# A change to a kernel

A Trainium2 kernel in Tile. Each change is traced through the code before it is run; then its result is given, and at the end why.

## The inputs

From the reference program:

~~~python
D_MODEL = 1024
BATCH = 1
SEQ = 256
DEPTH = 1
HEAD_DIM = 64
MOBA_HEADS = 8
DSA_HEADS = 8
N_HEADS = MOBA_HEADS + DSA_HEADS
MIX_WIDTH = N_HEADS * HEAD_DIM
MOBA_WIDTH = MOBA_HEADS * HEAD_DIM
DSA_WIDTH = DSA_HEADS * HEAD_DIM
MOBA_BLOCK = 256
MOBA_TOPK = 3
IDX_HEADS = 4
IDX_DIM = 64
DSA_TOPK_MAX = 256
N_BUCKETS = 32
MAX_DISTANCE = 4096
PEER_HEADS = 8
PEER_NKEYS = 128
PEER_EXPERTS = PEER_NKEYS * PEER_NKEYS
PEER_DKEY = 256
PEER_TOPK = 16
Q_CHUNK = 128
T_CHUNK = 128
EPS = 1e-6
PROJ_SIZES = (MOBA_WIDTH, MOBA_WIDTH, MOBA_WIDTH, DSA_WIDTH, DSA_WIDTH, DSA_WIDTH,
              IDX_HEADS * IDX_DIM, IDX_DIM, IDX_HEADS)
PROJ_WIDTH = 3 * MOBA_WIDTH + 3 * DSA_WIDTH + IDX_HEADS * IDX_DIM + IDX_DIM + IDX_HEADS
DEPTH_2 = 2
N_MIXERS = 2
ROPE_THETA = 10000.0
NORM_EPS = 1e-6
Q_BLOCK = 128
NSA_Q_HEADS = D_MODEL // HEAD_DIM
NSA_KV_HEADS = 4
NSA_GROUP = NSA_Q_HEADS // NSA_KV_HEADS
CMP_BLOCK = 32
CMP_STRIDE = 16
CMP_HIDDEN = 4 * HEAD_DIM
SEL_BLOCK = 64
def setup_inputs(seed=0):
    out = dict(first_inputs(seed))
    for name, value in second_inputs(seed + 1).items():
        if name != "x":
            out[name + "_2"] = value
    return out
def setup_inputs(seed=0):
    import zlib
    import numpy as np
    out = dict(_drawn_inputs(seed))
    spreads = {}
    factors = {'norm_attn': 7.068,
     'norm_ffn': 6.368,
     'norm_final': 7.559,
     'nsa_phi_b1_2': 44.17,
     'nsa_phi_b2_2': 41.144,
     'swa_sinks_2': 12.721,
     'ada_b_2': 3.611,
     'norm_g_2': 2.931,
     'nsa_cmp_pe_2': 4.271}
    for name, (base, spread) in spreads.items():
        noise = np.random.default_rng([zlib.crc32(name.encode()), seed]).standard_normal(out[name].shape)
        drawn = base * np.exp(spread * noise) if base else spread * noise
        out[name] = __import__('jax').numpy.asarray(drawn.astype(out[name].dtype))
    for name, factor in factors.items():
        out[name] = (out[name] * factor).astype(out[name].dtype)
    return out
~~~

## The kernel

This version passes the check below. Parts that the changes do not touch are left out, as marked.

~~~python
from collections import deque
import numpy as np
import concourse.bass as bass
from concourse import mybir
from concourse._compat import with_exitstack
F32 = mybir.dt.float32
F32R = mybir.dt.float32r
BF = mybir.dt.bfloat16
I32 = mybir.dt.int32
U32 = mybir.dt.uint32
AF = mybir.ActivationFunctionType
OP = mybir.AluOpType
AX = mybir.AxisListType.X
# ... lines 14 to 26 stand in the diff
        at[name] = (n, n + w)
        n += w
    return at, n
CC, C_N = _cols(_C)
PC, P_N = _cols(_P)
PAIRS = [(0, 1, 16), (1, 2, 8), (2, 4, 5), (4, 8, 3), (8, 16, 1)]
# ... lines 33 to 39 stand in the diff
    ring = ctx.enter_context(tc.tile_pool(name="ring", bufs=1))
    psum = ctx.enter_context(tc.tile_pool(name="psum", bufs=1, space=bass.MemoryType.PSUM))
    dram = ctx.enter_context(tc.tile_pool(name="dram", bufs=1, space=bass.MemoryType.DRAM))
# ... lines 43 to 46 left out
    hhi = perm.tile([128, KC, T], F32R, name="hhi")
    hlo = perm.tile([128, KC, T], F32R, name="hlo")
    ahi = perm.tile([128, 2, T], F32R, name="ahi")
    alo = perm.tile([128, 2, T], F32R, name="alo")
    idx_t = perm.tile([128, 2, T], BF, name="idx_t")
    g_t = perm.tile([128, T], F32, name="g_t")
    cres = perm.tile([128, 256], F32, name="cres")
# ... lines 54 to 59 stand in the diff
    wraw = perm.tile([128, RAW, 1024], F32, name="wraw")
    ident, ones_m = cres[:, 0:128], cres[:, 128:256]
    act = big.rearrange("p (i t) -> p i t", t=T)
    def view(v, *shape):
        if len(shape) == 2:
            v = v.rearrange("p (a b) -> p a b", a=shape[0])
        elif len(shape) == 3:
            v = v.rearrange("p (a b c) -> p a b c", a=shape[0], b=shape[1])
        elif len(shape) == 4:
            v = v.rearrange("p (a b c d) -> p a b c d", a=shape[0], b=shape[1], c=shape[2])
        return v
    class Arena:
        def __init__(self, start=0, end=NE * T):
            self.at, self.end = start, end
        def __call__(self, *shape):
            n = int(np.prod(shape))
            n += n % 2
            v = big[:, self.at:self.at + n]
            self.at += n
            assert self.at <= self.end, self.at
            return view(v[:, :int(np.prod(shape))], *shape)
        def many(self, count, *shape):
            return [self(*shape) for _ in range(count)]
    def ff(v):
        return v.bitcast(F32)
    def flat(v):
        return v.rearrange("p a b -> p (a b)")
    def P(name, lo=0, n=None):
        a, b = PC[name]
        return prmt[:, a + lo:b if n is None else a + lo + n]
    def const(dst, name, rows=128):
        a, b = CC[name]
        SP.dma_start(dst, cst[0:rows, a:b])
    class Ring:
        def __init__(self, views):
            self.v, self.i = list(views), 0
        def __call__(self):
            self.i += 1
            return self.v[(self.i - 1) % len(self.v)]
    def bank(tag):
        return psum.tile([128, 512], F32, name=f"ps_{tag}", tag=tag, bufs=1 if tag in "yz" else 2)
    bg, credit = deque(), [0.0]
    def later(cost, fn):
        bg.append((cost, fn))
    def tick(us):
        credit[0] = min(credit[0] + us, us)
        while bg and credit[0] > 0:
            cost, fn = bg.popleft()
            credit[0] -= cost
            fn()
    def drain(left=0):
        while len(bg) > left:
            bg.popleft()[1]()
    fills = deque()
    def fill(n=1):
        for _ in range(n):
            if fills:
                fills.popleft()()
# ... lines 118 to 120 left out
    def blocks(ap):
        return [ap[i] for i in range(ap.shape[0])]
    def mlp_plan(l):
        u, d = blocks(mup[l]), blocks(mdown[l])
        r = [u[0]]
        for i in range(32):
            r += u[i + 1:i + 2] + [d[i]]
        return r
# ... lines 129 to 150 stand in the diff
            self.loaded = self.done = self.used = 0
            self.parts = {}
        def load(self):
            while self.loaded < len(plan):
                i = self.loaded - RAW
                if i >= 0 and (self.used <= i if isinstance(plan[i], tuple) else self.done <= i):
                    return
                src = plan[self.loaded]
                SP.dma_start(wraw[:, self.loaded % RAW], src[1] if isinstance(src, tuple) else src)
                self.loaded += 1
        def split(self, upto):
            while self.done < min(upto, len(plan)):
# ... lines 163 to 168 left out
                else:
                    hi = ring.tile([128, 1024], F32R, name="whi", tag="whi", bufs=3)
                    lo = ring.tile([128, 1024], F32R, name="wlo", tag="wlo", bufs=3)
# ... lines 172 to 176 left out
        def get(self, raw=False):
            assert raw == isinstance(plan[self.used], tuple), self.used
            self.split(self.used + 3)
            self.used += 1
            return self.parts.pop(self.used - 1)
    ws = Stream()
    def lin(ps):
        w = []
        def part(q):
            if q == 0:
                w.extend(ws.get())
            hi, lo = w
# ... lines 189 to 194 left out
    def lin_pair_q(done, n=2):
        b = []
        def ps(i):
            if not b:
                b.append(bank("mm"))
            return b[0][:, i * T:(i + 1) * T]
        for i in range(n):
# ... lines 202 to 209 stand in the diff
            tick(us)
        return b
    def lin_tok_q(dst):
        b = []
        def part(g):
            if g == 0:
                b.extend(bank("mm") for _ in range(2))
            hi, lo = ws.get()
# ... lines 218 to 233 left out
    class Acc:
        def __init__(self):
            self.b = [bank("a"), bank("a"), bank("y"), bank("z")]
        def out(self, d):
            return self.b[d // 2][:, (d % 2) * T:(d % 2 + 1) * T]
        def add(self, ah, al, first, last):
            hi, lo = ws.get()
            for d in range(8):
                c, o = slice(d * 128, (d + 1) * 128), self.out(d)
                PE.matmul(o, hi[:, c], ah, start=first and d % 2 == 0, stop=False, skip_group_check=True)
                PE.matmul(o, hi[:, c], al, start=False, stop=False, skip_group_check=True)
                PE.matmul(o, lo[:, c], ah, start=False, stop=last, skip_group_check=True)
    split_i = [0]
    def split_act(a):
        i = split_i[0] % 2
        split_i[0] += 1
        ACT.activation(ahi[:, i], a, AF.Copy)
# ... lines 251 to 263 stand in the diff
                          start=(k == 0), stop=(k == KC - 1), skip_group_check=True)
            self.i += 1
# ... lines 266 to 278 stand in the diff
            self.tmp, self.tmp2 = ar(T), ar(T)
        def start(self, tag="s"):
            self.ps = bank(tag)[:, 0:T]
        def add(self, src, k, n=KC):
            s = self.sq()
            ACT.activation(s, src, AF.Square)
# ... lines 285 to 310 stand in the diff
            PE.matmul(b, j["q"][:, 128:256], flat(j["kz"]), start=True, stop=True)
        def soft(self, j):
# ... lines 313 to 315 left out
            ps = [[a[:, e * 128:(e + 1) * 128], b[:, e * 256:(e + 1) * 256]] for e in range(2)]
# ... lines 317 to 348 left out
        def evac(self, j, e):
            if e == 0:
                DVE.tensor_copy(j["pt"][:, e], j["b"][e][:, 0:384])
            else:
                ACT.activation(j["pt"][:, e], j["b"][e][:, 0:384], AF.Copy)
        def pv(self, j):
# ... lines 355 to 358 left out
            yb, pt, fresh = j["y"][0], j["pt"], j["first"] and "pre" not in j
            for i, q in ((0, slice(0, 256)), (1, slice(128, 256))):
                for e in range(2):
# ... lines 362 to 368 stand in the diff
            fill(fills[0])
            if self.j1:
# ... lines 371 to 373 left out
            elif self.j1:
                self.evac(self.j1, 1)
            if self.j1:
# ... lines 377 to 402 stand in the diff
        const(oh[0:32], "onehot", 32)
        const(flip, "flip")
        const(cm, "causal")
        b = bank("s")
        PE.matmul(b[0:16, 0:T], P("relT")[0:32], oh[0:32], start=True, stop=True)
        ACT.activation(nbr[:, 0:T], b[0:16, 0:T], AF.Copy)
        POOL.memset(nbr[:, T:384], BIG)
# ... lines 410 to 457 stand in the diff
        for jp in range(2):
            s = bank("s")[:, 0:2 * kn]
            PE.matmul(s, iq[:, jp, tt * 128:tt * 128 + 128], ikz[:, :, 0:kn], start=True, stop=True)
# ... lines 461 to 465 left out
    def idx_round(tt, i):
        o, src, dst = QT[tt], wk[i % 2], wk[(i + 1) % 2]
# ... lines 468 to 471 left out
    for tt in range(2):
        idx_scores(tt)
        for i in range(8):
            later((0.45, 0.85)[tt], lambda tt=tt, i=i: idx_round(tt, i))
    flush()
    at = Attn(ar)
    q_ring, k_ring = Ring(ar.many(2, T)), Ring(ar.many(2, 2, T))
    for v in k_ring.v:
        POOL.memset(v, 0.0)
    nbs_ring = Ring(ar.many(2, 2, 384))
    ready = deque()
    def evac_qk(b):
        q, kz = q_ring(), k_ring()
        ACT.activation(q, b[:, T:2 * T], AF.Copy, scale=-0.125)
        for e in range(2):
            r = slice(e * 64, e * 64 + 64)
            ACT.activation(kz[r, e], b[r, 0:T], AF.Copy)
        ready.append((q, kz))
    def t5_job(p):
# ... lines 491 to 493 left out
        def nbs():
# ... lines 495 to 498 left out
            for e in range(2):
                for i in range(2):
                    POOL.tensor_tensor(t[:, e, QT[i]], r[e][i], selp[:, QT[i]], op=OP.add)
            return [(t[:, e, QT[0]], t[:, e, QT[1]]) for e in range(2)]
# ... lines 503 to 514 stand in the diff
            fills.extend([a.step, a.step] + rest + [a.step, a.step])
        else:
            fills.extend([a.step] * 4)
        if p % 4 == 3:
            fills.extend([a.evac, a.turn])
# ... lines 520 to 525 stand in the diff
        tick(1.2)
    at.push()
    at.push()
# ... lines 529 to 538 stand in the diff
                                         op0=OP.mult, op1=OP.add)
# ... lines 540 to 552 stand in the diff
    const(io, "iota")
    DVE.tensor_copy(iota, io)
    qt_ring, s_ring, s2_ring = Ring(ar.many(2, 2, T)), Ring(ar.many(3, 4, 128)), Ring(ar.many(2, 128))
    top, idx, idxf = ar(2, 8, 2, 16), ar(2, 8, 2, 16).bitcast(U32), ar(2, 8, 2, 16)
    cand, gs, pos = ar(2, 8, NCAND), ar(2, 8, 16), ar(2, 8, 16).bitcast(U32)
    pf, ra, rb, step = (ar(2, 8, 16) for _ in range(4))
# ... lines 559 to 568 left out
        for tt in range(2):
            for p in range(2):
                later(1.15, lambda tt=tt, p=p: one(tt, p))
    def scores_of(h, qt):
        b = view(bank("a"), 4, 128)
        for tt in range(2):
            for p in range(2):
                PE.matmul(b[:, 2 * tt + p], qt[:, p, tt * 128:tt * 128 + 128], sk[:, 2 * h + p], start=True, stop=True)
        drain(4)
        s = s_ring()
        ACT.activation(s, b, AF.Copy)
# ... lines 580 to 586 stand in the diff
            scores_of(*prev)
        prev = (h, qt)
# ... lines 589 to 649 left out
    for tt in range(2):
        later(2.0, lambda tt=tt: candidates(tt))
        for h in range(8):
            later(0.85, lambda tt=tt, h=h: best(tt, h))
        later(0.3, lambda tt=tt: softmax_a(tt))
    for tt in range(2):
        later(0.5, lambda tt=tt: softmax_b(tt))
    ranks()
    for tt in range(2):
        for p in range(2):
            pick(tt, p)
        later(0.3, lambda tt=tt: turn(tt))
    def up_block(us=0):
        b = bank("mm")[:, 0:T]
        for i, f in enumerate(lin(lambda: b)):
            f()
            if us:
                tick(us / 4)
        return b
    for i in range(N1):
        ACT.activation(act[:, i], up_block(1.45), AF.Gelu)
    drain()
# ... lines 672 to 686 left out
    def gate_apply(oj, og, ts):
        b = view(bank("s"), 4, 128)
        for k in range(4):
            PE.matmul(b[:, k], ff(oj[:, k]), og[:, k], start=True, stop=True)
# ... lines 691 to 697 stand in the diff
        cur = gate_group(t0)
# ... lines 699 to 713 stand in the diff
        cur, nxt = nxt, (split_act(act[:, i + 1]) if i + 1 < NE else None)
        acc.add(*cur, first=(i == 0), last=(i == NE - 1))
        if N1 + i < NE:
# ... lines 717 to 809 stand in the diff
            b = bank("a")[:, 0:T]
            PE.matmul(b, rot, src, start=True, stop=True)
            u, v = tr(), t1()
            DVE.tensor_tensor(u, src, cos, op=OP.mult)
            DVE.tensor_tensor(v, b, sin, op=OP.mult)
            if isinstance(dst, tuple):
                for e in range(2):
                    r = slice(e * 64, e * 64 + 64)
                    DVE.tensor_tensor(dst[e][r], u[r], v[r], op=OP.add)
# ... lines 819 to 844 stand in the diff
    hid, hb, kccz, vbd = ar(2, 2, 60), ar(4), ar(2, 2, 15), ar(2, 2, 128)
    pc, cs = ar(2, 4, 32), ar(3, 2, 4)
# ... lines 847 to 852 left out
    def to_blocks(i, r):
        for c in range(2):
            for e in range(2):
                src = r[e * 64:e * 64 + 64, c]
# ... lines 857 to 868 left out
            DVE.tensor_tensor(hb[:, j], b[:, c, 60:61], P("phi_b1", 2 * i + c, 1), op=OP.add)
# ... lines 870 to 879 left out
    def token_v():
        b = view(bank("a"), 4, 128)
        for g in range(4):
            for s in range(2):
# ... lines 884 to 887 left out
                DVE.tensor_tensor(vbd[o:o + 15, g // 2, s, (g % 2) * 64:(g % 2) * 64 + 64], b[o:o + 15, g, 0:64],
                                  P("b2v")[o:o + 15], op=OP.add)
    def evac_raw(b, scale=1.0):
# ... lines 891 to 897 stand in the diff
    drain()
    to_blocks(1, r)
    to_blocks(0, ropd)
    for dst in (ksz, kwz):
# ... lines 902 to 909 stand in the diff
    fill()
    token_v()
# ... lines 912 to 916 left out
    def compressed(n):
        b = bank("s")[:, 0:120].rearrange("p (t s n) -> p t s n", t=2, s=4)
        for tt in range(2):
# ... lines 920 to 922 left out
        for tt in range(2):
# ... lines 924 to 929 left out
        DVE.tensor_reduce(nm, dd, axis=AX, op=OP.min)
        DVE.tensor_tensor(df, df, per_head(nm), op=OP.subtract)
        ACT.activation(dd, dd, AF.Exp, scale=-1.0)
        DVE.tensor_reduce(dn, dd, axis=AX, op=OP.add)
        DVE.reciprocal(sc, dn)
        DVE.tensor_tensor(sc, sc, gt[:, :, 0, 4 * n:4 * n + 4], op=OP.mult)
        DVE.tensor_tensor(pc.rearrange("p t s n -> p (t s) n")[:, :, 0:15], df, per_head(sc), op=OP.mult)
    def compressed_t(n):
        b = bank("a")
# ... lines 939 to 945 stand in the diff
        def pre(b):
            PE.matmul(b[:, 0:T], vbd[:, c, m % 2], pct[:, m // 2], start=True, stop=False, skip_group_check=True)
        r = []
        for br, kz in ((1, ksz), (2, kwz)):
            o = (br - 1) * 256 + c * 128
            j = dict(q=qr[:, m], kz=kz[:, c], nb=cm_nb, m=m, y=yb, first=(br == 1), last=(br == 2),
                     v=[[vt[:, i, o + e * 64:o + e * 64 + 64] for i in range(2)] for e in range(2)],
                     gate=gt[:, :, br, 2 * m:2 * m + 2].rearrange("p t e -> p e t"))
# ... lines 954 to 964 left out
    flush()
    for n in range(4):
# ... lines 967 to 972 stand in the diff
        at.push(jobs[0], (1, 1))
        compressed_t(n)
        for j in jobs[1:]:
            at.push(j, (1, 1))
# ... lines 977 to 982 stand in the diff
    if dump:
        dump("x2", x)
    mlp(0)
    if dump:
        dump("x3", x)
    ar = Arena(base)
    rope = make_rope(ar)
    sw, nsink = ar(T), ar(16)
    const(sw, "window")
    DVE.tensor_scalar(nsink, P("sinks"), -1.0, None, op0=OP.mult)
# ... lines 993 to 999 stand in the diff
        for tt in range(2):
            PE.transpose(b[:, tt * 128:tt * 128 + 128], r[:, 1, tt * 128:tt * 128 + 128], ident)
        ACT.activation(flat(vt), b[:, 0:T], AF.Copy)
    later(1.0, swa_kv)
    at = Attn(ar)
# ... lines 1005 to 1011 left out
    fill()
    drain()
    flush()
    for n in range(4):
# ... lines 1016 to 1033 stand in the diff
    def put(name, v):
        a, b = CC[name]
        c[:v.shape[0], a:b] = v
# ... lines 1037 to 1042 left out
    rot = np.zeros((128, 128), f)
# ... lines 1044 to 1056 left out
    inv = (f(1.0) / (f(10000.0) ** (np.arange(0, 64, 2, dtype=f) / f(64)))).astype(f)
# ... lines 1058 to 1066 left out
def _feat(w):
    n = w.shape[1] // 128
    return np.ascontiguousarray(w.reshape(8, 128, n, 128).transpose(2, 1, 0, 3)).reshape(n, 128, 1024)
# ... lines 1070 to 1075 left out
def _layout(i):
# ... lines 1077 to 1079 left out
    def put(name, v):
        a, b = PC[name]
        prm[:v.shape[0], a:b] = v
# ... lines 1083 to 1091 left out
    put("b2k", np.tile(i["nsa_phi_b2_2"][0, 0], 2)[:, None])
    put("b2v", np.tile(i["nsa_phi_b2_2"][0, 1][None], (128, 1)))
    pe = i["nsa_cmp_pe_2"][0]
    put("pe", np.concatenate([_vec(pe[0].reshape(-1)), _vec(pe[1].reshape(-1))], 1))
# ... lines 1096 to 1105 stand in the diff
        order += [win[:, 2048 + 128 * p:2176 + 128 * p], win[:, 1536 + 128 * p:1664 + 128 * p]]
# ... lines 1107 to 1113 stand in the diff
    phi2 = i["nsa_phi_w2_2"][0].reshape(2, 2, 128, 64).transpose(0, 2, 1, 3)
    r = {
        "cst": _constants(), "prm": prm,
        "x_in": np.ascontiguousarray(i["x"][0].T.reshape(8, 128, 256).transpose(1, 0, 2)),
# ... lines 1118 to 1121 left out
        "win_v": np.concatenate([_tokw(win[:, 1024:1536]), _tokw(win[:, 2560:3072])]),
        "wout1": _feat(i["w_out"][0]),
        "wq": _feat(i["peer_wq"][0]),
# ... lines 1125 to 1133 stand in the diff
        "sin_f": _feat(np.concatenate([swi[:, 1024:1280], swi[:, cols(slot16)]], 1)),
        "sout": _feat(i["swa_w_out_2"][0][cols(slot16)]),
        "mup": np.stack([_feat(i["mlp_w_up_2"][l]) for l in range(2)]),
# ... lines 1137 to 1139 left out
def kernel(**inputs):
# ... lines 1141 to 1144 left out
    arrays, args = {}, []
    for name, a in _layout(inputs).items():
        arrays[f"{name}_dram"] = a = np.ascontiguousarray(a)
        args.append(nc.dram_tensor(f"{name}_dram", a.shape, mybir.dt.from_np(a.dtype), kind="ExternalInput").ap())
# ... lines 1149 to 1154 left out
~~~

## The check

Each version is built for the chip and then run in the instruction-level simulator with its race detector on. The run must end, and the outputs must be finite and agree with the reference within bounds. A version can fail by a data race, a semaphore race, a deadlock, NaN or inf, wrong values, a read of memory that it has not written, or a refusal by the build. The simulator fills memory that was never written with NaN and refuses most reads of bytes that still belong to an earlier tile. Tile gives a tile its slot at its first write; tiles of one tag take their slots in the order in which the code first writes them, while other ready work may be reordered; a deadlock over slots is found when the kernel is built.

## Change 1, to the kernel above

~~~diff
--- before.py
+++ after.py
@@ -14,13 +14,13 @@
 T, KC = 256, 8
 BIG, HUGE, EPS = 1e30, 3e38, 1e-6
 NE = 128
+LN_EXP = "natural_log_exp_and_others"
 RAW = 3
 N1 = 48
 _C = [("ident", 128), ("ones", 128), ("iota", 128), ("rot", 128), ("causal", 256), ("window", 256),
       ("cmp", 30), ("valid", 1), ("inv", 1), ("onehot", 256), ("flip", 128), ("pick", 4)]
 _P = [("c", 8), ("c2", 8), ("b_ada", 48), ("b_ada2", 96), ("n_attn", 8), ("n_ffn", 8), ("n_fin", 8),
-      ("ng2", 64), ("phi_b1", 4), ("b2k", 1), ("b2v", 64), ("pe", 32), ("sinks", 16), ("iw", 32),
-      ("relT", 16)]
+      ("ng2", 64), ("phi_b1", 4), ("b2k", 1), ("b2v", 64), ("pe", 32), ("sinks", 16), ("relT", 16)]
 def _cols(spec):
     at, n = {}, 0
     for name, w in spec:
@@ -33,7 +33,7 @@
 NCAND = sum((b - a) * n for a, b, n in PAIRS)
 @with_exitstack
 def two_blocks_kernel(ctx, tc, cst, prm, x_in, pos_in, ada1, ada2, win_f, win_v, wout1, wq, subk, pu, pv,
-                      nin_f, nin_v, ngate, phi1, phi2, nout, sin_f, sout, mup, mdown, out, dump=None):
+                      nin_f, nin_v, phi1, phi2, nout, sin_f, sout, mup, mdown, out, dump=None):
     nc = tc.nc
     PE, ACT, DVE, POOL, SP = nc.tensor, nc.scalar, nc.vector, nc.gpsimd, nc.sync
     perm = ctx.enter_context(tc.tile_pool(name="perm", bufs=1))
@@ -54,6 +54,7 @@
     iota = perm.tile([128, 128], BF, name="iota")
     mods = perm.tile([128, 3, 48], F32, name="mods")
     aux = perm.tile([128, 64], F32, name="aux")
+    eps = perm.tile([128, 1], F32, name="eps")
     prmt = perm.tile([128, P_N], F32, name="prmt")
     pick4 = perm.tile([128, 4], F32, name="pick4")
     rows = perm.tile([128, 512], F32, name="rows")
@@ -129,22 +130,16 @@
     def ada_plan(ap, s):
         return [("raw", ap[s, i]) for i in range(16)]
     fw, vw = blocks(win_f), blocks(win_v)
-    plan = ada_plan(ada1, 0) + fw[0:3] + vw[0:4] + fw[3:5]
-    more = ada_plan(ada1, 1) + ada_plan(ada1, 2)
-    for p in range(8):
-        plan += vw[4:8] if p == 3 else []
-        for i in range(2):
-            plan += fw[2 * p + 5 + i:2 * p + 6 + i] + more[4 * p + 2 * i:4 * p + 2 * i + 2]
+    plan = fw[0:3] + vw[0:4] + fw[3:11] + vw[4:8] + fw[11:]
     plan += blocks(wout1) + blocks(wq)
     bu, bv = blocks(pu), blocks(pv)
     plan += bu[:N1]
-    for l in range(2):
-        for i in range(3):
-            plan += ada_plan(ada2[l], i)
+    for i in range(3):
+        plan += ada_plan(ada2[0], i)
     for i in range(NE):
         plan += [bv[i]] + bu[N1 + i:N1 + i + 1]
     fw, vw = blocks(nin_f), blocks(nin_v)
-    plan += fw[0:8] + vw + fw[8:16] + blocks(nout) + mlp_plan(0)
+    plan += fw[0:9] + vw + fw[9:17] + blocks(nout) + mlp_plan(0)
     plan += blocks(sin_f) + blocks(sout) + mlp_plan(1)
     class Stream:
         def __init__(self):
@@ -202,8 +197,20 @@
             fills.extend(lin(lambda i=i: ps(i)))
         last = fills.pop()
         fills.append(lambda: (last(), done(b[0])))
-    def lin_pair(n=2, us=1.3):
+    def lin_pair(n=2, us=1.3, outer=False):
         b = bank("mm")
+        if outer:
+            w = [ws.get() for _ in range(n)]
+            for k in range(KC):
+                for i, (hi, lo) in enumerate(w):
+                    o, c = b[:, i * T:(i + 1) * T], slice(k * 128, (k + 1) * 128)
+                    last = k == KC - 1
+                    PE.matmul(o, hi[:, c], hhi[:, k], start=(k == 0 and i == 0), stop=False, skip_group_check=True)
+                    PE.matmul(o, hi[:, c], hlo[:, k], start=False, stop=False, skip_group_check=True)
+                    PE.matmul(o, lo[:, c], hhi[:, k], start=False, stop=last, skip_group_check=True)
+                if k % 2:
+                    tick(us * n / 4)
+            return b
         for i in range(n):
             for f in lin(lambda: b[:, i * T:(i + 1) * T]):
                 f()
@@ -251,13 +258,24 @@
         DVE.tensor_tensor(alo[:, i], a, ff(ahi[:, i]), op=OP.subtract)
         return ahi[:, i], alo[:, i]
     class Ada:
-        def __init__(self, l, s, cnd, bias):
+        def __init__(self, l, s, cnd, bias, src=None, slots=None, ahead=4, on=SP):
             self.m, self.cnd, self.b, self.i = mods[:, l, 16 * s:16 * s + 16], cnd, bias, 0
+            self.src, self.slots, self.ahead, self.on, self.w = src, slots, ahead, on, deque()
+        def load(self):
+            while len(self.w) < self.ahead and self.i + len(self.w) < 16:
+                w = self.slots()
+                self.on.dma_start(w, self.src[self.i + len(self.w)])
+                self.w.append(w)
+        def get(self):
+            if self.slots is None:
+                return ws.get(raw=True)
+            self.load()
+            return self.w.popleft()
         def step(self):
             k, half = divmod(self.i, 2)
             if self.i == 0:
                 self.ps = bank("z")
-            w = ws.get(raw=True)
+            w = self.get()
             for c in range(2):
                 r = (2 * half + c) * 32
                 PE.matmul(self.ps[r:r + 32], self.cnd[:, k:k + 1].to_broadcast([128, 32]), w[:, c * 512:(c + 1) * 512],
@@ -266,13 +284,31 @@
         def evac(self):
             ACT.activation(rows, self.ps, AF.Copy)
         def turn(self):
-            ps = bank("z")
+            ps = bank("s")
             for a in range(4):
                 PE.matmul(ps[:, 0:16].rearrange("p (c a) -> p a c", a=4)[:, a], rows[:, a * 128:(a + 1) * 128],
                           pick4, start=True, stop=True)
             DVE.tensor_tensor(self.m, ps[:, 0:16], self.b, op=OP.add)
         def steps(self):
             return [self.step] * 16 + [self.evac, self.turn]
+    class AdaV(Ada):
+        def __init__(self, *args, acc, **kw):
+            super().__init__(*args, **kw)
+            self.acc = acc
+        def step(self):
+            k, half = divmod(self.i, 2)
+            w, a, c = self.get(), self.acc[:, half * 1024:(half + 1) * 1024], self.cnd[:, k:k + 1]
+            if k == 0:
+                DVE.tensor_scalar(a, w, c, None, op0=OP.mult)
+            else:
+                DVE.scalar_tensor_tensor(a, w, c, a, op0=OP.mult, op1=OP.add)
+            self.i += 1
+        def evac(self):
+            ps = bank("s")
+            for c in range(4):
+                PE.matmul(ps[32 * c:32 * c + 32], ones_m[:, 0:32], self.acc[:, c * 512:(c + 1) * 512],
+                          start=True, stop=True, skip_group_check=True)
+            ACT.activation(rows, ps, AF.Copy, scale=1024.0)
     class Norm:
         def __init__(self, ar):
             self.sq = Ring(ar.many(4, T))
@@ -285,26 +321,29 @@
             PE.matmul(self.ps, ones_m, s, start=(k == 0), stop=(k == n - 1))
         def finish(self, dst, scale=1.0):
             v, t = self.tmp, self.tmp2
+            ACT.activation(dst, self.ps, AF.Ln, bias=eps, scale=scale)
             DVE.tensor_scalar(v, self.ps, scale, EPS, op0=OP.mult, op1=OP.add)
-            DVE.reciprocal(dst, v)
-            ACT.activation(dst, dst, AF.Sqrt)
+            ACT.activation(dst, dst, AF.Exp, scale=-0.5)
             DVE.tensor_tensor(t, dst, dst, op=OP.mult)
-            DVE.tensor_tensor(t, t, v, op=OP.mult)
-            DVE.tensor_scalar(t, t, -0.5, 1.5, op0=OP.mult, op1=OP.add)
-            DVE.tensor_tensor(dst, dst, t, op=OP.mult)
-    def make_h(nrm, r, a, b, keep):
+            DVE.scalar_tensor_tensor(t, t, -0.5, v, op0=OP.mult, op1=OP.mult)
+            DVE.scalar_tensor_tensor(dst, t, 1.5, dst, op0=OP.add, op1=OP.mult)
+    def make_h(nrm, r, b):
+        t = [nrm.sq(), None]
+        DVE.tensor_tensor(t[0], y[:, 0], r, op=OP.mult)
         for k in range(KC):
-            f, t = (y[:, k] if keep else nrm.sq()), nrm.sq()
-            DVE.tensor_tensor(t, x[:, k], r, op=OP.mult)
-            ACT.activation(f, t, AF.Identity, bias=b[:, k:k + 1], scale=a[:, k:k + 1])
-            ACT.activation(hhi[:, k], f, AF.Copy)
-            DVE.tensor_tensor(hlo[:, k], f, ff(hhi[:, k]), op=OP.subtract)
+            if k + 1 < KC:
+                t[(k + 1) % 2] = nrm.sq()
+                DVE.tensor_tensor(t[(k + 1) % 2], y[:, k + 1], r, op=OP.mult)
+            u, c = t[k % 2], b[:, k:k + 1]
+            ACT.activation(hhi[:, k], u, AF.Identity, bias=c)
+            DVE.scalar_tensor_tensor(hlo[:, k], u, c, ff(hhi[:, k]), op0=OP.add, op1=OP.subtract)
     def scale1p(dst, m, g):
         DVE.scalar_tensor_tensor(dst, m, 1.0, g, op0=OP.add, op1=OP.mult)
     class Attn:
         def __init__(self, ar):
             self.p, self.pt, self.st = Ring(ar.many(3, 2, 384)), Ring(ar.many(2, 2, 384)), Ring(ar.many(4, 16))
             self.j1 = self.j2 = None
+            self.direct, self.kept = False, 0
         def scores(self, j):
             a, b = j["s"] = bank("s"), bank("s")
             PE.matmul(a[:, 0:256], j["q"][:, 0:128], j["kz"][:, :, 0:128], start=True, stop=True)
@@ -362,7 +401,17 @@
                     PE.matmul(yb[e * 64:e * 64 + 64, q], j["v"][e][i], pt[:, e, i * 256:384 if i else 256],
                               start=fresh and i == 0, stop=j["last"] and i == 1, skip_group_check=True)
             if j["last"]:
-                ACT.activation(y[:, j["m"]], yb[:, 0:T], AF.Copy)
+                k = j["m"]
+                if self.direct:
+                    ACT.activation(hhi[:, k], yb[:, 0:T], AF.Copy)
+                    DVE.tensor_tensor(hlo[:, k], yb[:, 0:T], ff(hhi[:, k]), op=OP.subtract)
+                if dump or not self.direct:
+                    ACT.activation(y[:, k], yb[:, 0:T], AF.Copy)
+                    self.kept = k + 1
+        def split(self):
+            self.direct = True
+            for k in range(self.kept):
+                later(0.35, lambda k=k: split_y(k))
         def push(self, j=None, fills=(2, 2)):
             if j:
                 self.scores(j)
@@ -377,26 +426,29 @@
                 self.evac(self.j1, 0)
             if j:
                 self.norm(j)
+            tick(1.0)
             fill(fills[1])
             if self.j2:
                 self.pv(self.j2)
             self.j1, self.j2 = j, self.j1
-    def split_y():
-        for k in range(KC):
-            ACT.activation(hhi[:, k], y[:, k], AF.Copy)
-            DVE.tensor_tensor(hlo[:, k], y[:, k], ff(hhi[:, k]), op=OP.subtract)
+    def split_y(k):
+        ACT.activation(hhi[:, k], y[:, k], AF.Copy)
+        DVE.tensor_tensor(hlo[:, k], y[:, k], ff(hhi[:, k]), op=OP.subtract)
     QT = (slice(0, 128), slice(128, 384))
     SP.dma_start(prmt, prm)
     SP.dma_start(cres, cst[:, 0:256])
     const(pick4, "pick")
-    cond, mul, iwt, m8 = aux[:, 0:16], aux[:, 16:24], aux[:, 24:32], aux[:, 32:40]
+    DVE.memset(eps, EPS)
+    cond, mul, iwt, m8, mulp = (aux[:, a:b] for a, b in ((0, 16), (16, 24), (24, 32), (32, 40), (40, 48)))
     ACT.activation(cond, prmt[:, 0:16], AF.Silu)
+    ACT.preload_act_table_set(LN_EXP)
     ar = Arena()
     nrm = Norm(ar)
     rv = ar(T)
     nb, cm = ar(16, T), ar(T)
-    ws.load()
     SP.dma_start(x, x_in)
+    ad = Arena(NE * T - 6144 - 8192)
+    slots = Ring(ad.many(8, 1024))
     tm = Arena(NE * T - 6144)
     oh, nbr, flip, skew = tm(T), tm(384)[0:16], tm(128), tm(16, T)
     def bias_rows():
@@ -410,48 +462,54 @@
         nbd = dram.tile([16, 384], F32, name="nbd")
         POOL.dma_start(nbd, nbr)
         da = nbd[:]
-        POOL.dma_start(skew, bass.AP(tensor=da.tensor, offset=da.offset, ap=[[1, 128], [384, 16], [1, T]]))
+        return da
+    def bias_skew(da):
+        SP.dma_start(skew, bass.AP(tensor=da.tensor, offset=da.offset, ap=[[1, 128], [384, 16], [1, T]]))
     def bias_flip(h):
         b = bank("a")
         PE.matmul(b, flip, flat(skew[:, h:h + 2]), start=True, stop=True)
         ACT.activation(flat(nb[:, h:h + 2]), b, AF.Copy)
-    ada = Ada(0, 0, cond[:, 0:8], P("b_ada", 0, 16))
-    for i, f in enumerate(ada.steps()):
+    nrm.start("mm")
+    for k in range(KC):
+        nrm.add(x[:, k], k)
+    nrm.finish(rv)
+    for k in range(KC):
+        DVE.tensor_tensor(y[:, k], x[:, k], rv, op=OP.mult)
+    adas = [Ada(0, s, cond[:, 0:8], P("b_ada", 16 * s, 16), ada1[s], slots, 7) for s in range(3)]
+    for i, f in enumerate(adas[0].steps()):
         f()
-        if i == 2:
-            bias_rows()
-        if i == 4:
-            nrm.start("mm")
-            for k in range(KC):
-                nrm.add(x[:, k], k)
-            nrm.finish(rv)
-        if 8 <= i < 16:
-            bias_flip(2 * i - 16)
+        if i == 8:
+            da = bias_rows()
+        if i == 15:
+            ws.split(3)
+    adas[1].load()
     scale1p(mul, mods[:, 0, 8:16], P("n_attn"))
-    make_h(nrm, rv, mul, mods[:, 0, 0:8], keep=True)
-    if dump:
-        dump("h1", y)
+    for k in range(KC):
+        c = slice(k, k + 1)
+        ACT.activation(hhi[:, k], y[:, k], AF.Identity, bias=mods[:, 0, c], scale=mul[:, c])
+        DVE.tensor_scalar(y[:, k], y[:, k], mul[:, c], mods[:, 0, c], op0=OP.mult, op1=OP.add)
+        DVE.tensor_tensor(hlo[:, k], y[:, k], ff(hhi[:, k]), op=OP.subtract)
     iq, ik, ikz, rel = ar(2, T), ar(T), ar(2, T), ar(2, 2 * T)
     wk, selp = ar.many(2, 384), ar(384)
     POOL.memset(ikz, 0.0)
-    ACT.activation(flat(iq), lin_pair(), AF.Copy)
+    ACT.activation(flat(iq), lin_pair(outer=True), AF.Copy)
+    bias_skew(da)
     b = lin_pair(1)
     ACT.activation(ik, b[:, 0:T], AF.Copy)
+    sq = nrm.sq()
+    ACT.activation(sq[0:64], b[0:64, 0:T], AF.Square)
     vm, vd = ar(2, 512), ar(2, 512)
     lin_tok_q(vm)
     fill()
     nrm.start("a")
-    nrm.add(b[:, 0:T], 0, 1)
+    PE.matmul(nrm.ps, ones_m[0:64], sq[0:64], start=True, stop=True)
     b = bank("a")
     for tt in range(2):
-        for k in range(KC):
-            PE.matmul(b[:, tt * 4:tt * 4 + 4], y[:, k, tt * 128:tt * 128 + 128], P("iw", k * 4, 4),
-                      start=(k == 0), stop=(k == KC - 1))
+        PE.transpose(b[:, tt * 4:tt * 4 + 4], ik[64:68, tt * 128:tt * 128 + 128], ident[64:68, 64:68])
     ACT.activation(iwt, b[:, 0:8], AF.Copy, scale=0.5)
-    nrm.finish(rv, 8.0)
-    for e in range(2):
-        r = slice(e * 64, e * 64 + 64)
-        DVE.tensor_tensor(ikz[r, e], ik[r], rv[r], op=OP.mult)
+    nrm.finish(rv, 16.0)
+    DVE.tensor_tensor(ikz[0:64, 0], ik[0:64], rv[0:64], op=OP.mult)
+    ACT.activation(ikz[64:128, 1], ikz[0:64, 0], AF.Copy)
     fill()
     def idx_scores(tt):
         kn, o = 128 * (tt + 1), QT[tt]
@@ -503,12 +561,14 @@
         return dict(q=q, kz=kz, nb=nbs, m=p, y=[], first=True, last=True,
                     v=[[vt[:, i, c + e * 64:c + e * 64 + 64] for i in range(2)] for e in range(2)])
     lin_pair_q(evac_qk)
+    for h in range(0, 16, 2):
+        fill()
+        bias_flip(h)
     flush()
-    adas = [Ada(0, s, cond[:, 0:8], P("b_ada", 16 * s, 16)) for s in (1, 2)]
     for p in range(8):
         if p == 3:
             lin_tok_q(vd)
-        a = adas[p // 4]
+        a = adas[1 + p // 4]
         if p < 7:
             lin_pair_q(evac_qk)
             rest = [fills.pop() for _ in range(4)][::-1]
@@ -520,6 +580,8 @@
         if p == 4:
             drain()
         n = len(fills)
+        if p == 7:
+            at.split()
         at.push(t5_job(p), (n // 2, n - n // 2))
         tick(1.2)
         flush()
@@ -529,10 +591,10 @@
     if dump:
         dump("selp", selp)
         dump("y1", y)
-    split_y()
-    def out_proj(nrm, gate):
+    drain()
+    def out_proj(nrm, gate, mul):
         for m in range(4):
-            b = lin_pair()
+            b = lin_pair(outer=(m == 0))
             for i in range(2):
                 k = 2 * m + i
                 DVE.scalar_tensor_tensor(x[:, k], b[:, i * T:(i + 1) * T], gate[:, k:k + 1], x[:, k],
@@ -540,13 +602,15 @@
             if m == 0:
                 nrm.start()
             for i in range(2):
-                nrm.add(x[:, 2 * m + i], 2 * m + i)
-    out_proj(nrm, mods[:, 0, 16:24])
+                k = 2 * m + i
+                nrm.add(x[:, k], k)
+                ACT.activation(y[:, k], x[:, k], AF.Copy, scale=mul[:, k:k + 1])
+    scale1p(mul, mods[:, 0, 32:40], P("n_ffn"))
+    out_proj(nrm, mods[:, 0, 16:24], mul)
     nrm.finish(rv)
     if dump:
         dump("x1", x)
-    scale1p(mul, mods[:, 0, 32:40], P("n_ffn"))
-    make_h(nrm, rv, mul, mods[:, 0, 24:32], keep=False)
+    make_h(nrm, rv, mods[:, 0, 24:32])
     ar = Arena(N1 * T)
     sk, io = ar(16, 128), ar(128)
     POOL.dma_start(sk, subk)
@@ -580,7 +644,7 @@
         lists(h, s)
     prev = None
     for h in range(8):
-        b = lin_pair()
+        b = lin_pair(outer=(h == 0))
         qt = qt_ring()
         ACT.activation(flat(qt), b, AF.Copy)
         if prev:
@@ -691,7 +755,7 @@
         av = act[:, :, ts].rearrange("p i t -> p t i")
         DVE.tensor_tensor(av[:, :, 0:N1], av[:, :, 0:N1], b[:, :, 0:N1], op=OP.mult)
         ACT.activation(av[:, :, N1:NE], b[:, :, N1:NE], AF.Copy)
-    adas = deque(f for l in range(2) for s in range(3)
+    adas = deque(f for l in range(1) for s in range(3)
                  for f in Ada(1 + l, s, cond[:, 8:16], P("b_ada2", 48 * l + 16 * s, 16)).steps())
     prev = None
     for t0 in range(0, T, 4):
@@ -699,15 +763,58 @@
         if prev:
             gate_apply(*prev)
         prev = cur
-        for _ in range(2 if t0 % 16 < 12 else 1):
-            if adas:
-                adas.popleft()()
+        if adas:
+            adas.popleft()()
     gate_apply(*prev)
     while adas:
         adas.popleft()()
     if dump:
         dump("gact", act[:, 0:N1])
     tmp_ring = Ring([yf[:, 0:T], yf[:, T:2 * T]])
+    ar = Arena(16 * T)
+    nrm = Norm(ar)
+    rv = ar(T)
+    cos, sin, rot, ang, kk = ar(T), ar(T), ar(128), ar(T), ar(T)
+    cm, invc, valid, ncmp = ar(T), ar(1), ar(1), ar(30)
+    base = ar.at
+    p1, p2, posi = [ar(16, 256), ar(16, 256)], [ar(2, 64), ar(2, 64)], ar(T).bitcast(I32)
+    base_nsa = ar.at
+    accs, slots = Arena(0, 16 * T).many(2, 2048), Ring(Arena(16 * T).many(4, 1024))
+    assert ar.at < 110 * T
+    adas = deque()
+    for s in range(3):
+        adas += AdaV(2, s, cond[:, 8:16], P("b_ada2", 48 + 16 * s, 16), ada2[1, s], slots, 2, ACT,
+                     acc=accs[s % 2]).steps()
+    def rope_tables():
+        SP.dma_start(posi, pos_in[0].partition_broadcast(128))
+        for dst, name in ((rot, "rot"), (cm, "causal"), (invc, "inv"), (valid, "valid"), (ncmp, "cmp")):
+            const(dst, name)
+        DVE.tensor_copy(ang, posi)
+        DVE.tensor_scalar(ang, ang, invc, None, op0=OP.mult)
+        two_pi = 2 * np.pi
+        magic = 12582912.0
+        DVE.tensor_scalar(kk, ang, 1 / two_pi, magic, op0=OP.mult, op1=OP.add)
+        DVE.tensor_scalar(kk, kk, magic, None, op0=OP.subtract)
+        c1 = 6.28125
+        c2 = float(np.float32(np.floor((two_pi - c1) * 2 ** 22) / 2 ** 22))
+        c3 = float(np.float32(two_pi - c1 - c2))
+        for c in (c1, c2, c3):
+            DVE.scalar_tensor_tensor(ang, kk, -c, ang, op0=OP.mult, op1=OP.add)
+    def rope_tables_2():
+        ACT.activation(sin, ang, AF.Sin, scale=0.5)
+        ACT.activation(kk, ang, AF.Sin, scale=0.25)
+        ACT.preload_act_table_set(LN_EXP)
+        DVE.tensor_tensor(cos, sin, sin, op=OP.mult)
+        DVE.tensor_scalar(cos, cos, -2.0, 1.0, op0=OP.mult, op1=OP.add)
+        DVE.tensor_tensor(kk, kk, kk, op=OP.mult)
+        DVE.tensor_scalar(kk, kk, -4.0, 2.0, op0=OP.mult, op1=OP.add)
+        DVE.tensor_tensor(sin, sin, kk, op=OP.mult)
+    def load_phi():
+        for i in range(2):
+            POOL.dma_start(p1[i], phi1[i])
+            POOL.dma_start(p2[i], phi2[i])
+    ng = lambda l, i: P("ng2", (l * 4 + i) * 8, 8)
+    once = {NE - 8: rope_tables, NE - 6: rope_tables_2, NE - 10: load_phi}
     acc = Acc()
     nxt = split_act(act[:, 0])
     for i in range(NE):
@@ -717,93 +824,87 @@
             t = tmp_ring()
             ACT.activation(t, up_block(), AF.Gelu)
             DVE.tensor_tensor(act[:, N1 + i], act[:, N1 + i], t, op=OP.mult)
-    ar = Arena()
-    nrm = Norm(ar)
-    rv = ar(T)
+        if i >= 34 and adas and (i % 8 != 7 if i < NE - N1 else i % 3 == 0):
+            if adas[0].__name__ != "step":
+                adas.popleft()()
+            adas.popleft()()
+        if i in once:
+            once[i]()
+    assert not adas
+    scale1p(mul, mods[:, 1, 8:16], ng(0, 0))
     nrm.start()
     for k in range(KC):
         DVE.scalar_tensor_tensor(x[:, k], acc.out(k), mods[:, 0, 40 + k:41 + k], x[:, k], op0=OP.mult, op1=OP.add)
         nrm.add(x[:, k], k)
     nrm.finish(rv)
+    nrm.start()
     for k in range(KC):
         DVE.scalar_tensor_tensor(x[:, k], x[:, k], P("n_fin", k, 1), rv, op0=OP.mult, op1=OP.mult)
+        nrm.add(x[:, k], k)
+        ACT.activation(y[:, k], x[:, k], AF.Copy, scale=mul[:, k:k + 1])
     if dump:
         dump("xa", x)
         dump("mods", mods)
-    ng = lambda l, i: P("ng2", (l * 4 + i) * 8, 8)
-    base = ar.at
-    def pre_norm(l, i, keep=False):
-        nrm.start()
+        dump("cos", cos)
+        dump("sin", sin)
+    def scales(l, i):
+        scale1p(mulp, mods[:, 1 + l, 16 + 24 * i:24 + 24 * i], ng(l, 2 * i + 1))
+        l, i = (l, 1) if i == 0 else (l + 1, 0)
+        if l < 2:
+            scale1p(mul, mods[:, 1 + l, 8 + 24 * i:16 + 24 * i], ng(l, 2 * i))
+    def post_norm(last=False):
+        nrm.finish(rv)
+        if not last:
+            nrm.start()
+        t = [nrm.sq(), None]
+        DVE.tensor_tensor(t[0], y[:, 0], rv, op=OP.mult)
         for k in range(KC):
-            nrm.add(x[:, k], k)
+            if k + 1 < KC:
+                t[(k + 1) % 2] = nrm.sq()
+                DVE.tensor_tensor(t[(k + 1) % 2], y[:, k + 1], rv, op=OP.mult)
+            DVE.tensor_tensor(x[:, k], x[:, k], t[k % 2], op=OP.add)
+            if last:
+                if k % 2:
+                    SP.dma_start(out[:, k - 1:k + 1], x[:, k - 1:k + 1])
+            else:
+                nrm.add(x[:, k], k)
+                ACT.activation(y[:, k], x[:, k], AF.Copy, scale=mul[:, k:k + 1])
+    def pre_norm(l, i):
         nrm.finish(rv)
-        scale1p(mul, mods[:, 1 + l, 8 + 24 * i:16 + 24 * i], ng(l, 2 * i))
-        make_h(nrm, rv, mul, mods[:, 1 + l, 24 * i:8 + 24 * i], keep)
-    def post_norm(l, i):
-        nrm.finish(rv)
-        scale1p(mul, mods[:, 1 + l, 16 + 24 * i:24 + 24 * i], ng(l, 2 * i + 1))
-        for k in range(KC):
-            t = nrm.sq()
-            DVE.tensor_tensor(t, y[:, k], rv, op=OP.mult)
-            DVE.scalar_tensor_tensor(x[:, k], t, mul[:, k:k + 1], x[:, k], op0=OP.mult, op1=OP.add)
+        make_h(nrm, rv, mods[:, 1 + l, 24 * i:8 + 24 * i])
     def mixer_out(l):
-        split_y()
+        scales(l, 0)
         for m in range(4):
-            b = lin_pair()
-            DVE.tensor_copy(flat(y[:, 2 * m:2 * m + 2]), b)
+            b = lin_pair(outer=(m == 0))
             if m == 0:
                 nrm.start()
             for i in range(2):
-                nrm.add(b[:, i * T:(i + 1) * T], 2 * m + i)
-        post_norm(l, 0)
+                k = 2 * m + i
+                nrm.add(b[:, i * T:(i + 1) * T], k)
+                ACT.activation(y[:, k], b[:, i * T:(i + 1) * T], AF.Copy, scale=mulp[:, k:k + 1])
+        post_norm()
     def mlp(l):
         pre_norm(l, 1)
         ar = Arena(base)
         rl, sq = Ring(ar.many(2, T)), Ring(ar.many(2, T))
-        def up():
-            b, t, s = up_block(), rl(), sq()
+        scales(l, 1)
+        def up(b):
+            t, s = rl(), sq()
             ACT.activation(t, b, AF.Relu)
             DVE.tensor_tensor(s, t, t, op=OP.mult)
             return split_act(s)
+        b = lin_pair(outer=True)
         acc = Acc()
-        nxt = up()
-        for i in range(32):
-            cur, nxt = nxt, (up() if i < 31 else None)
-            acc.add(*cur, first=(i == 0), last=(i == 31))
+        cur, nxt = up(b[:, 0:T]), up(b[:, T:2 * T])
+        acc.add(*cur, first=True, last=False)
+        for i in range(1, 32):
+            cur, nxt = nxt, (up(up_block()) if i < 31 else None)
+            acc.add(*cur, first=False, last=(i == 31))
         nrm.start()
         for k in range(KC):
-            DVE.tensor_copy(y[:, k], acc.out(k))
-            nrm.add(y[:, k], k)
-        post_norm(l, 1)
-    ar = Arena(base)
-    cos, sin, rot, posi = ar(T), ar(T), ar(128), ar(T).bitcast(I32)
-    cm, invc, valid, ncmp = ar(T), ar(1), ar(1), ar(30)
-    SP.dma_start(posi, pos_in[0].partition_broadcast(128))
-    for dst, name in ((rot, "rot"), (cm, "causal"), (invc, "inv"), (valid, "valid"), (ncmp, "cmp")):
-        const(dst, name)
-    ang, kk = ar(T), ar(T)
-    DVE.tensor_copy(ang, posi)
-    DVE.tensor_scalar(ang, ang, invc, None, op0=OP.mult)
-    two_pi = 2 * np.pi
-    magic = 12582912.0
-    DVE.tensor_scalar(kk, ang, 1 / two_pi, magic, op0=OP.mult, op1=OP.add)
-    DVE.tensor_scalar(kk, kk, magic, None, op0=OP.subtract)
-    c1 = 6.28125
-    c2 = float(np.float32(np.floor((two_pi - c1) * 2 ** 22) / 2 ** 22))
-    c3 = float(np.float32(two_pi - c1 - c2))
-    for c in (c1, c2, c3):
-        DVE.scalar_tensor_tensor(ang, kk, -c, ang, op0=OP.mult, op1=OP.add)
-    ACT.activation(sin, ang, AF.Sin, scale=0.5)
-    ACT.activation(kk, ang, AF.Sin, scale=0.25)
-    DVE.tensor_tensor(cos, sin, sin, op=OP.mult)
-    DVE.tensor_scalar(cos, cos, -2.0, 1.0, op0=OP.mult, op1=OP.add)
-    DVE.tensor_tensor(kk, kk, kk, op=OP.mult)
-    DVE.tensor_scalar(kk, kk, -4.0, 2.0, op0=OP.mult, op1=OP.add)
-    DVE.tensor_tensor(sin, sin, kk, op=OP.mult)
-    if dump:
-        dump("cos", cos)
-        dump("sin", sin)
-    base = ar.at - 512
+            nrm.add(acc.out(k), k)
+            DVE.tensor_scalar(y[:, k], acc.out(k), mulp[:, k:k + 1], None, op0=OP.mult)
+        post_norm(last=(l == 1))
     def make_rope(ar):
         tr, t1 = Ring(ar.many(2, T)), Ring(ar.many(2, T))
         def rope(src, dst):
@@ -819,26 +920,18 @@
             else:
                 DVE.tensor_tensor(dst, u, v, op=OP.add)
         return rope
-    ar = Arena(base)
+    ar = Arena(base_nsa)
     rope = make_rope(ar)
-    wg = ar(8, 48)
-    SP.dma_start(wg, ngate)
-    p1 = [ar(16, 256), ar(16, 256)]
-    p2 = [ar(2, 64), ar(2, 64)]
-    for i in range(2):
-        POOL.dma_start(p1[i], phi1[i])
-        POOL.dma_start(p2[i], phi2[i])
-    pre_norm(0, 0, keep=True)
-    if dump:
-        dump("h2", y)
-    gt = ar(2, 3, 16)
-    b = view(bank("a"), 2, 256)
-    for tt in range(2):
-        for k in range(KC):
-            PE.matmul(b[:, tt, 0:48], y[:, k, tt * 128:tt * 128 + 128], wg[:, k], start=(k == 0), stop=(k == KC - 1))
-    for tt in range(2):
-        ACT.activation(gt[:, tt], b[:, tt, 0:48].rearrange("p (a b) -> p a b", a=3), AF.Sigmoid)
-    DVE.tensor_scalar(gt[:, 0, 0], gt[:, 0, 0], valid, None, op0=OP.mult)
+    pre_norm(0, 0)
+    gt, gf = ar(2, 3, 16), ar(T)
+    def gates(b):
+        ACT.activation(gf, b[:, 0:T], AF.Exp, scale=-1.0)
+        DVE.tensor_scalar(gf, gf, 1.0, None, op0=OP.add)
+        b = bank("a")
+        for tt in range(2):
+            PE.transpose(b[:, tt * 48:tt * 48 + 48], gf[0:48, tt * 128:tt * 128 + 128], ident[0:48, 0:48])
+        DVE.reciprocal(gt.rearrange("p t a b -> p (t a b)"), b[:, 0:96])
+        DVE.tensor_scalar(gt[:, 0, 0], gt[:, 0, 0], valid, None, op0=OP.mult)
     raw, x2 = Ring(ar.many(3, 2, T)), [ar(5, T), ar(5, T)]
     ropd = ar(2, T)
     ksz, kwz, vt, qr = ar(2, 2, T), ar(2, 2, T), ar(2, 512), ar(8, T)
@@ -891,7 +984,7 @@
         r = raw()
         ACT.activation(flat(r), b, AF.Copy, scale=scale)
         return r
-    r = evac_raw(lin_pair())
+    r = evac_raw(lin_pair(outer=True))
     for c in range(2):
         later(1.1, lambda c=c, r=r: rope(r[:, c], ropd[:, c]))
     r = evac_raw(lin_pair(us=2.2))
@@ -902,8 +995,10 @@
         r = evac_raw(lin_pair(us=2.2))
         for c in range(2):
             later(1.4, lambda c=c, r=r, dst=dst: rope(r[:, c], (dst[:, c, 0], dst[:, c, 1])))
+    gates(lin_pair(1))
     hidden(1)
     hidden(0)
+    ACT.preload_act_table_set(LN_EXP)
     lin_tok_q(vt)
     fill()
     drain()
@@ -939,7 +1034,7 @@
         for tt in range(2):
             PE.transpose(b[:, tt * 128:tt * 128 + 128], pc[:, tt].rearrange("p a b -> p (a b)"), ident)
         ACT.activation(pct[:, n], b[:, 0:T], AF.Copy)
-    at = Attn(ar)
+    at = Attn(Arena(0, 16 * T))
     cm_nb = [(cm[:, 128:T], cm)] * 2
     def nsa_jobs(m):
         yb, c = [], m // 4
@@ -967,6 +1062,8 @@
         drain()
         if n < 3:
             lin_pair_q(evac_q(n + 1))
+        else:
+            at.split()
         compressed(n)
         fill(1)
         jobs = nsa_jobs(2 * n) + nsa_jobs(2 * n + 1)
@@ -977,6 +1074,7 @@
         flush()
     at.push()
     at.push()
+    drain()
     if dump:
         dump("y2", y)
     mixer_out(0)
@@ -993,7 +1091,7 @@
     pre_norm(1, 0)
     raw, kz, vt, qr = Ring(ar.many(3, 2, T)), ar(2, T), ar(2, 128), ar(8, T)
     POOL.memset(kz, 0.0)
-    r = evac_raw(lin_pair())
+    r = evac_raw(lin_pair(outer=True))
     def swa_kv():
         rope(r[:, 0], (kz[:, 0], kz[:, 1]))
         b = bank("a")
@@ -1016,18 +1114,20 @@
         drain()
         if n < 3:
             lin_pair_q(evac_q(n + 1))
+        else:
+            at.split()
         at.push(swa_job(2 * n), (2, 2))
         at.push(swa_job(2 * n + 1), (2, 2))
         flush()
     at.push()
     at.push()
+    drain()
     if dump:
         dump("y3", y)
     mixer_out(1)
     if dump:
         dump("x4", x)
     mlp(1)
-    SP.dma_start(out, x)
 def _constants():
     f = np.float32
     c = np.zeros((128, C_N), f)
@@ -1096,10 +1196,9 @@
     slot16 = np.array([8 * e + m for m in range(8) for e in range(2)])
     put("sinks", np.tile(i["swa_sinks_2"][0][slot16][None], (128, 1)))
     win = i["w_in"][0]
-    put("iw", np.ascontiguousarray(win[:, 3392:3396].reshape(8, 128, 4).transpose(1, 0, 2)).reshape(128, 32))
     put("relT", np.ascontiguousarray(i["rel_bias"].T))
     ikw = win[:, 3328:3392]
-    order = [win[:, 3072:3328], ikw, ikw]
+    order = [win[:, 3072:3328], ikw, win[:, 3392:3396], np.zeros((1024, 60), f)]
     for p in range(4):
         order += [win[:, 512 + 128 * p:640 + 128 * p], win[:, 128 * p:128 * p + 128]]
     for p in range(4):
@@ -1107,7 +1206,8 @@
     nin = i["nsa_w_in_2"][0]
     nslot = np.array([(2 * (m // 4) + e) * 4 + m % 4 for m in range(8) for e in range(2)])
     cols = lambda s: (s[:, None] * 64 + np.arange(64)[None]).reshape(-1)
-    gate = nin[:, 2560:2608].reshape(1024, 16, 3)[:, nslot].transpose(0, 2, 1).reshape(8, 128, 48).transpose(1, 0, 2)
+    gate = nin[:, 2560:2608].reshape(1024, 16, 3)[:, nslot].transpose(0, 2, 1).reshape(1024, 48)
+    gate = np.concatenate([gate, np.zeros((1024, 80), f)], 1)
     kd = lambda n: nin[:, 1024 + 256 * n:1280 + 256 * n]
     swi = i["swa_w_in_2"][0]
     phi1 = i["nsa_phi_w1_2"][0].reshape(2, 16, 128, 256).transpose(0, 2, 1, 3)
@@ -1125,9 +1225,8 @@
         "subk": np.ascontiguousarray(i["peer_subkeys"][0].reshape(16, 128, 128).transpose(2, 0, 1)),
         "pu": np.ascontiguousarray(i["peer_u"][0].reshape(128, 128, 8, 128).transpose(0, 3, 2, 1)).reshape(128, 128, 1024),
         "pv": i["peer_v"][0].reshape(128, 128, 1024),
-        "nin_f": _feat(np.concatenate([kd(0), kd(1), kd(2), kd(4), nin[:, cols(nslot)]], 1)),
+        "nin_f": _feat(np.concatenate([kd(0), kd(1), kd(2), kd(4), gate, nin[:, cols(nslot)]], 1)),
         "nin_v": _tokw(np.concatenate([kd(3), kd(5)], 1)),
-        "ngate": np.ascontiguousarray(gate),
         "phi1": np.ascontiguousarray(phi1),
         "phi2": np.ascontiguousarray(phi2),
         "nout": _feat(i["nsa_w_out_2"][0][cols(nslot)]),
~~~

### Trace

1. The diff in order.
- Constants: `LN_EXP` is added, `iw` leaves `_P`, and `ngate` leaves the signature. A tile `eps` [128,1] is added.
- `plan`: the raw blocks of `ada1` and of `ada2[1]` leave the weight ring.
- `lin_pair` gains `outer` (k-outer, both halves of one "mm" bank).
- `Ada` can load its own weights into `slots`, `turn` moves from tag "z" to "s", and `AdaV` accumulates on DVE.
- `Norm.finish` uses Ln and Exp, and `make_h` reads `y`.
- `Attn.pv` may write `hhi`/`hlo` directly, and `split` queues `split_y`.
- Setup: `ad = Arena(NE * T - 6144 - 8192)` and `slots = Ring(ad.many(8, 1024))` are views of `big`. The first norm and the bias code move.
- Index part: `ikw` is no longer duplicated, and the `iw` columns become rows 64:68 of `ik`.
- Attention loop: `adas[1 + p // 4]`, `at.split()`, `drain()`.
- PEER, rope, mixers and MLPs: scales folded into `y`, tables built inside the PEER loop, `gates`, per-pair output DMA.
- Host: `order`, `nin_f` and the gate padding.

2. `finish`: dst = Ln(scale·ps + eps), then Exp(-0.5·) gives an rsqrt. `t = (dst² * -0.5) * v` and `dst = (t + 1.5) * dst` is one Newton step. `DVE.memset(eps, EPS)` precedes the first `finish`. The arithmetic agrees with the old step.

3. Index norm: before, 128 rows (64 duplicated) with scale 8; now `ones_m[0:64]` over 64 rows with scale 16. Both give the same mean. `ik[64:68]` holds the four `iw` columns, and the transpose uses `ident[64:68, 64:68]`, so both operands start at partition 64. `ikz[64:128, 1]` comes from `ikz[0:64, 0]` after its DVE write. This part holds.

4. `plan`: fw[0:3] feed `lin_pair` (2) and `lin_pair(1)`, vw[0:4] feed `lin_tok_q(vm)`, fw[3:11] cover four pairs (one before the loop, then p = 0, 1, 2), vw[4:8] come at p == 3, and fw[11:] follow. Consumption at p = 3 is `lin_tok_q(vd)` and then a pair, which matches. Raw entries remain only for `ada2[0]`, used by `Ada` with `slots=None`. For `nin_f`, 9 blocks precede `vw` and the ninth is the gate, used by `gates(lin_pair(1))` before `lin_tok_q(vt)`. The order closes.

5. Is the space of `slots` free of other views of `big`? `NE * T` = 32768, so `ad` starts at 32768 − 14336 = 18432, and slot 0 is columns 18432 to 19456. `tm` starts at 26624, where the eighth slot ends, so those two do not meet.
`ar = Arena()` starts at 0 and its end is 32768, so its assert cannot notice `ad`. In elements per partition:
- Norm: 4·256 + 2·256 = 1536; `rv` to 1792.
- `nb` 4096 to 5888; `cm` to 6144.
- `iq` 512, `ik` 256, `ikz` 512, `rel` 1024: to 8448.
- `wk` 768, `selp` 384: to 9600.
- `vm`, `vd` 1024 each: to 11648.
- `Attn(ar)`: `p` 3·768 = 2304, `pt` 1536, `st` 64: to 15552.
- `q_ring` 512 to 16064; `k_ring` 1024 to 17088.
- `nbs_ring`, 2 views of 768: 17088 to 17856 and 17856 to 18624.
The second `nbs_ring` view ends at 18624, 192 columns inside slot 0. Those are e = 1, columns 192 to 383, which `t[:, e, QT[1]]` (128:384) writes.

6. Does slot 0 hold live weights when that view is written? The ring has 8 slots and each `Ada` makes 16 loads, so loads 0 and 8 of each fall in slot 0. With `ahead` 7, step 0 of `adas[2]` loads w0 to w6, step 1 loads w7, and step 2 loads w8 into slot 0. Step 8 pops w8. Each p gives four steps, so w8 is written at p = 4 (step 2) and read at p = 6 (step 8, among the first six of the 12 fills: four linear parts, then two steps).
The lines opening `nbs` are left out. `if p == 4: drain()` finishes the `selp` rounds, so the `selp` adds most likely serve jobs p = 4 to 7. Then p = 5 takes the second view. If all jobs use the ring, p = 1 takes it, between `adas[1]` step 2 (p = 0) and step 8 (p = 2), with the same result.

7. Could the write at p = 5 come after step 8? `push` prints `self.scores(j)`, `fill(fills[0])`, three unseen lines, and later `self.norm(j)`, all for the current j. `soft`, which needs the bias, has to precede `norm` on that j, so the view is written inside push 5. Step 8 is in push 6. Only a bias built elsewhere would escape this, and no printed line does so.

8. Tile orders the overlapping accesses in program order on `big`: DMA of w8, POOL writes of `t`, then the PE read. So there is no race; the read simply takes bias numbers for 192 of the 1024 weight columns. It is also not a read of a released tile, since `big` is one tile.

9. What sizes follow? `POOL.memset(nbr[:, T:384], BIG)` puts 1e30 at future keys through `skew` and `nb`. The overlap is keys 64 to 255 of queries 128 to 255, so part of it is causal-masked 1e30. Step 8 multiplies by `cond` and sums over 128 partitions into the first half of mods 32:48, the feed-forward scale for about 192 features. `scale1p` and `y = x * mul` then give about 1e30 to 1e31, `hhi`/`hlo` carry it through PEER, and `Gelu` and the gate leave `x` near that size. `nrm.add` squares `x`: above 3.4e38, so inf. `finish`: Ln(inf) = inf, Exp(-0.5·inf) = 0, then 0 · inf in `t * -0.5 * v` is NaN.

10. The remaining places, briefly. `accs` fill `Arena(0, 16 * T)` exactly (2·2048), and the `AdaV` slots fill 16T to 32T. Steps start at i = 34, after `act[0..31]` and the split of i + 1 = 34 are past, so that reuse is clean. Rope tables are written from i = 118 on, below 110T. `ACT.activation(rows, ps, AF.Copy, scale=1024.0)` undoes a 1/1024 in `ones_m`, consistent with the mean in step 3. `at.split` queues `split_y` for kept k only, and `drain()` runs before the projection.

11. The fault met first is the 192-column overlap of `nbs_ring` with slot 0. It is deterministic on every schedule, subject only to the unseen body of `push`. It feeds 1e30-scale values into a modulation and reaches a Square, so non-finite numbers are expected before any comparison of values. Finite wrong values are the second possibility.

Verdict before the run: it produces NaN or inf (chance of passing: 12 in 100).

### Result

The version produced NaN or inf.

~~~text
NonfiniteError: dt.float32@xres_69_set:[[2048, 128], [1, 256]]_acted has 32640 nonfinite elements, 99.609375%
~~~

## Trying a fix

Steps 5 to 9 found it: the overlap's 1e30 reaches `x`. `xres` is `x`; `[[2048, 128], [1, 256]]` is one `x[:, k]`, 32640 is 255 tokens times 128 partitions, fitting overflow at the Square after PEER. `tm` needs 4864 of 6144 columns, so `ad` can move up.

~~~diff
--- before.py
+++ after.py
@@ -448,7 +448,7 @@
     nb, cm = ar(16, T), ar(T)
     SP.dma_start(x, x_in)
-    ad = Arena(NE * T - 6144 - 8192)
+    ad = Arena(NE * T - 5120 - 8192)
     slots = Ring(ad.many(8, 1024))
-    tm = Arena(NE * T - 6144)
+    tm = Arena(NE * T - 5120)
     oh, nbr, flip, skew = tm(T), tm(384)[0:16], tm(128), tm(16, T)
     def bias_rows():
~~~

`ad` becomes columns 19456 to 27648, above the last `nbs_ring` view at 18624, and `tm` runs from 27648 to 32512, within 32768. All eight slots stay. An unseen allocation from `ar` beyond 832 columns would overlap again, one from `tm` beyond 256 would hit its assert. The later `AdaV` slots are last read at i = 111, before tables arrive at 118. A second fault or a values bound remains the main risk. Chance of passing: 80 in 100.

The patched version passed the check.

The pass bears out the overlap: moving two starting points was enough. It does not show which bias write did the harm. It cures the fault, drops nothing of the change, and was not run on a chip. The forecast's "last read at i = 111" is false: the last slot read is at i = 108, and 111 runs `evac` and `turn`. Its "tables arrive at 118" is false too: 118 runs `load_phi`, whose `p1` overlaps the old slots, and the rope tables come at 120. That `xres` is `x` rests on a left-out line. `ar = Arena()` remains unguarded; an `end` at the start of `ad` would mend that.

## Why change 1 failed

Two views of one tile that are live together must not share bytes. Tile orders accesses to the same bytes but keeps no value for a later reader, and the assert in `Arena` knows only its own end.

Before the change the old layout was harmless, because the raw `Ada` weights lay in `wraw`, outside `big`. A chip would be harmed as well: the code orders the overwrite before the read.

The trace in hindsight. The cause was right; step 5 decided it.

All of step 9's 192 columns take foreign numbers. The printed causal mask by itself puts 1e30 in 127 of them, keys 129 to 255, where the flipped `skew` holds `nbr` at 127 − p + j ≥ 256. Whether `selp` adds 1e30 in the others is not printed.

Steps 6 and 7 rest on left-out lines of `nbs` and `push`. The result favours their p = 5 reading: a corrupted attention gate from `adas[1]` would be expected to spoil all 256 tokens, yet the count fits one token that stayed finite. That one likely escaped through `Gelu` outputs of zero.

Step 10 is off in "Rope tables are written from i = 118 on": i = 118 runs `load_phi`, and `rope_tables` first runs at i = 120. Step 11's second possibility, finite wrong values, did not occur. The patched version showed no second fault.

To carry over. When a change carves a second arena out of a shared tile, add up the first arena's last view against the new start, because an assert on the tile's full size sees no overlap; then check whether the two views are live together.
